# Moving the low-half split of the expert-input tables from GpSimd to VectorE during the scatter phase, with the one-hot batch loop re-tripped per token block

A Trainium2 kernel in raw Bass, reviewed for correctness before it was run.

## The reference

~~~python
import math
import jax, jax.numpy as jnp
from jax import lax
import numpy as np
D_MODEL = 1024
BATCH = 1
SEQ = 512
DEPTH = 1
CHUNK = 64
D_MIX = D_MODEL
D_POOL = D_MIX // 2
D_LRU = D_MIX - D_POOL
POOL_WINDOWS = (2, 4, 8, 16)
POOL_GROUPS = len(POOL_WINDOWS)
POOL_GW = D_POOL // POOL_GROUPS
LRU_HEADS = 8
LRU_HD = D_LRU // LRU_HEADS
CONV_W = 4
LRU_C = 8.0
PEER_HEADS = 8
PEER_NKEYS = 128
PEER_N = PEER_NKEYS * PEER_NKEYS
PEER_DKEY = 256
PEER_TOPK = 16
PEER_BLOCK = 128
LN_EPS = 1e-5
ALPHA = (2.0 * DEPTH) ** 0.25
BETA = (8.0 * DEPTH) ** -0.25
kernel_name = "hybrid_pool_rglru_peer_deepnorm_adaln"
def layer_norm(x, g, b):
    xf = x.astype(jnp.float32)
    mu = jnp.mean(xf, axis=-1, keepdims=True)
    var = jnp.mean(jnp.square(xf - mu), axis=-1, keepdims=True)
    y = (xf - mu) * lax.rsqrt(var + LN_EPS)
    return (y * g.astype(jnp.float32) + b.astype(jnp.float32)).astype(x.dtype)
def pool_mixer(p, w_grp, scale):
    B, S, _ = p.shape
    pf = p.astype(jnp.float32).reshape(B, S, POOL_GROUPS, POOL_GW)
    cs = jnp.cumsum(pf, axis=1)
    count = jnp.arange(1, S + 1, dtype=jnp.float32)
    outs = []
    for g, w in enumerate(POOL_WINDOWS):
        cg = cs[:, :, g]
        lag = jnp.pad(cg[:, :S - w], ((0, 0), (w, 0), (0, 0)))
        mean = (cg - lag) / jnp.minimum(count, float(w))[None, :, None]
        outs.append(mean - pf[:, :, g])
    y = jnp.stack(outs, axis=2).astype(p.dtype)
    y = jnp.einsum('bsgi,gij->bsgj', y, w_grp).reshape(B, S, D_POOL)
    return y * scale
def _lin_rec_combine(left, right):
    a1, b1 = left
    a2, b2 = right
    return a1 * a2, a2 * b1 + b2
def rglru_mixer(xr, yg, conv_w, conv_b, wa, ba, wx, bx, lam):
    B, S, _ = xr.shape
    xc = lax.conv_general_dilated(xr, conv_w, window_strides=(1,), padding=((CONV_W - 1, 0),),
                                  dimension_numbers=('NWC', 'WIO', 'NWC'),
                                  feature_group_count=D_LRU) + conv_b
    xh = xc.reshape(B, S, LRU_HEADS, LRU_HD)
    r = jax.nn.sigmoid(jnp.einsum('bshi,hij->bshj', xh, wa) + ba).reshape(B, S, D_LRU)
    i = jax.nn.sigmoid(jnp.einsum('bshi,hij->bshj', xh, wx) + bx).reshape(B, S, D_LRU)
    log_a = -LRU_C * jax.nn.softplus(-lam.astype(jnp.float32)) * r.astype(jnp.float32)
    a = jnp.exp(log_a)
    b = jnp.sqrt(-jnp.expm1(2.0 * log_a)) * (i * xc).astype(jnp.float32)
    _, h = lax.associative_scan(_lin_rec_combine, (a, b), axis=1)
    return h.astype(xr.dtype) * jax.nn.gelu(yg)
def peer(h, w_q, k1, k2, u, v):
    B, S, D = h.shape
    T = B * S
    half = PEER_DKEY // 2
    hf = h.reshape(T, D)
    q = (hf @ w_q).reshape(T, PEER_HEADS, PEER_DKEY).astype(jnp.float32)
    q = (q - jnp.mean(q, -1, keepdims=True)) * lax.rsqrt(jnp.var(q, -1, keepdims=True) + LN_EPS)
    s1 = jnp.einsum('thd,nd->thn', q[..., :half], k1.astype(jnp.float32))
    s2 = jnp.einsum('thd,nd->thn', q[..., half:], k2.astype(jnp.float32))
    v1, i1 = lax.top_k(s1, PEER_TOPK)
    v2, i2 = lax.top_k(s2, PEER_TOPK)
    cand = (v1[..., :, None] + v2[..., None, :]).reshape(T, PEER_HEADS, PEER_TOPK * PEER_TOPK)
    vs, j = lax.top_k(cand, PEER_TOPK)
    e = (jnp.take_along_axis(i1, j // PEER_TOPK, axis=-1) * PEER_NKEYS
         + jnp.take_along_axis(i2, j % PEER_TOPK, axis=-1))
    g = jax.nn.softmax(vs, axis=-1).astype(h.dtype)
    nb = T // PEER_BLOCK
    hk = PEER_HEADS * PEER_TOPK
    xb_all = hf.reshape(nb, PEER_BLOCK, D)
    eb_all = e.reshape(nb, PEER_BLOCK, hk)
    gb_all = g.reshape(nb, PEER_BLOCK, hk)
    def block(args):
        xb, eb, gb = args
        act = jax.nn.gelu(jnp.einsum('td,tkd->tk', xb, u[eb]))
        return jnp.einsum('tk,tkd->td', gb * act, v[eb])
    out = lax.map(block, (xb_all, eb_all, gb_all))
    return out.reshape(B, S, D)
def setup_inputs(seed: int = 0) -> dict:
    key = jax.random.key(seed)
    ks = jax.random.split(key, 32)
    f32 = jnp.float32
    D = D_MODEL
    L = DEPTH
    def nrm(k, shape, s):
        return jax.random.normal(k, shape, f32) * s
    gate_slots = jnp.repeat(jnp.array([0.0, 0.0, 1.0, 0.0, 0.0, 1.0], f32), D)
    a_c = jax.random.uniform(ks[15], (L, D_LRU), f32, 0.9, 0.999)
    a0 = a_c ** (1.0 / LRU_C)
    return {
        "x": nrm(ks[0], (BATCH, SEQ, D), 1.0),
        "c": nrm(ks[1], (BATCH, D), 1.0),
        "ln0_g": 1.0 + nrm(ks[2], (D,), 0.02),
        "ln0_b": nrm(ks[3], (D,), 0.02),
        "ada_w": nrm(ks[4], (L, D, 6 * D), 0.2 * D ** -0.5),
        "ada_b": gate_slots + nrm(ks[5], (L, 6 * D), 0.02),
        "w_in": nrm(ks[6], (L, D, D_POOL + 2 * D_LRU), D ** -0.5),
        "pool_w": nrm(ks[7], (L, POOL_GROUPS, POOL_GW, POOL_GW), POOL_GW ** -0.5),
        "pool_scale": 1.0 + nrm(ks[8], (L, D_POOL), 0.02),
        "conv_w": nrm(ks[9], (L, CONV_W, 1, D_LRU), CONV_W ** -0.5),
        "conv_b": nrm(ks[10], (L, D_LRU), 0.02),
        "lru_wa": nrm(ks[11], (L, LRU_HEADS, LRU_HD, LRU_HD), LRU_HD ** -0.5),
        "lru_ba": nrm(ks[12], (L, LRU_HEADS, LRU_HD), 0.02),
        "lru_wx": nrm(ks[13], (L, LRU_HEADS, LRU_HD, LRU_HD), LRU_HD ** -0.5),
        "lru_bx": nrm(ks[14], (L, LRU_HEADS, LRU_HD), 0.02),
        "lru_lambda": jnp.log(a0) - jnp.log1p(-a0),
        "w_out": nrm(ks[16], (L, D_MIX, D), BETA * D_MIX ** -0.5),
        "ln1_g": 1.0 + nrm(ks[17], (L, D), 0.02),
        "ln1_b": nrm(ks[18], (L, D), 0.02),
        "peer_wq": nrm(ks[19], (L, D, PEER_HEADS * PEER_DKEY), D ** -0.5),
        "peer_k1": nrm(ks[20], (L, PEER_NKEYS, PEER_DKEY // 2), (PEER_DKEY // 2) ** -0.5),
        "peer_k2": nrm(ks[21], (L, PEER_NKEYS, PEER_DKEY // 2), (PEER_DKEY // 2) ** -0.5),
        "peer_u": nrm(ks[22], (L, PEER_N, D), D ** -0.5),
        "peer_v": nrm(ks[23], (L, PEER_N, D), BETA),
        "ln2_g": 1.0 + nrm(ks[24], (L, D), 0.02),
        "ln2_b": nrm(ks[25], (L, D), 0.02),
    }
def reference(x, c, ln0_g, ln0_b, ada_w, ada_b, w_in, pool_w, pool_scale, conv_w, conv_b,
              lru_wa, lru_ba, lru_wx, lru_bx, lru_lambda, w_out, ln1_g, ln1_b,
              peer_wq, peer_k1, peer_k2, peer_u, peer_v, ln2_g, ln2_b):
    x = layer_norm(x, ln0_g, ln0_b)
    cond = jax.nn.silu(c)
    for l in range(DEPTH):
        mod = cond @ ada_w[l] + ada_b[l]
        sh1, sc1, g1, sh2, sc2, g2 = [m[:, None, :] for m in jnp.split(mod, 6, axis=-1)]
        h = x * (1.0 + sc1) + sh1
        z = h @ w_in[l]
        zp = z[..., :D_POOL]
        zx = z[..., D_POOL:D_POOL + D_LRU]
        zg = z[..., D_POOL + D_LRU:]
        y_pool = pool_mixer(zp, pool_w[l], pool_scale[l])
        y_lru = rglru_mixer(zx, zg, conv_w[l], conv_b[l], lru_wa[l], lru_ba[l],
                            lru_wx[l], lru_bx[l], lru_lambda[l])
        y = jnp.concatenate([y_pool, y_lru], axis=-1) @ w_out[l]
        x = layer_norm(ALPHA * x + g1 * y, ln1_g[l], ln1_b[l])
        h = x * (1.0 + sc2) + sh2
        y = peer(h, peer_wq[l], peer_k1[l], peer_k2[l], peer_u[l], peer_v[l])
        x = layer_norm(ALPHA * x + g2 * y, ln2_g[l], ln2_b[l])
    return x
_drawn_inputs = setup_inputs
def setup_inputs(seed=0):
    import zlib
    import numpy as np
    out = dict(_drawn_inputs(seed))
    spreads = {}
    factors = {'lru_ba': 19.445, 'lru_bx': 5.725, 'ln2_g': 8.167, 'ln2_b': 8.021, 'pool_scale': 2.791}
    for name, (base, spread) in spreads.items():
        noise = np.random.default_rng([zlib.crc32(name.encode()), seed]).standard_normal(out[name].shape)
        drawn = base * np.exp(spread * noise) if base else spread * noise
        out[name] = __import__('jax').numpy.asarray(drawn.astype(out[name].dtype))
    for name, factor in factors.items():
        out[name] = (out[name] * factor).astype(out[name].dtype)
    return out
~~~

## The kernel before

This version passed the check below.

Parts that the change does not touch are left out, as marked.

~~~python
from contextlib import ExitStack
import concourse.bass as bass
from concourse import mybir
from concourse.alu_op_type import AluOpType as ALU
F32 = mybir.dt.float32
F32R = mybir.dt.float32r
F16 = mybir.dt.float16
U32 = mybir.dt.uint32
ACT = mybir.ActivationFunctionType
AX = mybir.AxisListType
P = 128
D = 1024
KD = D // P
S = 512
TB = S // P
NMOD = 6
WINDOWS = (2, 4, 8, 16)
NG = len(WINDOWS)
CONV_W = 4
H = 8
DK = 256
NK = 128
K = 16
PICKS = H * K
CHUNK_C = 512
PIECES = ([("ada", j) for j in range(4)] + [("win", 1), ("ada", 4), ("ada", 5), ("win", 0), ("ada", 6), ("ada", 7)]
          + [("win", 2), ("ada", 8), ("ada", 9), ("wout", 0), ("wout", 1), ("ada", 10)]
          + [("wq", 0), ("ada", 11), ("wq", 1), ("wq", 2), ("wq", 3)])
GATE_PIECES = (4, 5, 10, 11)
SLOTS = 4
SLOT_OF = [n % SLOTS for n in range(len(PIECES) - 5)] + [0, 3, 1, 2, 3]
CAND_A = 4 * K
CAND = CAND_A + (K - 4) * 4
LN_EPS = 1e-5
ALPHA = 2.0 ** 0.25
LRU_C = 8.0
DROPPED = -3.0e38
PAD_P = max(WINDOWS)
PAD_C = 4
NT = NK
GT = 2
RT = 2 * GT
OUTS = 2 * TB
TOK = 2
PAIRS = 4
BATCH = PAIRS * TOK
BUFS = 4
STAGE_T = 64
NST = S // STAGE_T
T_TURN, T_RANK, T_SCATTER, T_STORE = 22, 24, 4 * TB, 8
T_EARLY = T_RANK + T_SCATTER + T_STORE
GATE_UP = 2.0 ** 15
COLS = {}
# ... lines 54 to 59 left out
NCOLS = _n
ROWS = ("ln0_g", "ln0_b", "ln1_g", "ln1_b", "ln2_g", "ln2_b", "gate1_b", "gate2_b")
FIN_POOL = 3
BANKS_X = (2, 3, 4, 5)
BANKS_H = (4, 5, 0, 1)
NZ = 12
Y_BANKS = 6
BANKS_RANK = (7, 1)
BANKS_SCATTER = (7, 6)
AT_SCORES = (6, 12)
AT_EXP = 20
C_ID, C_IOTA, C_ONE, C_MEAN, C_EPS, C_CNT = 0, P, 2 * P, 3 * P, 3 * P + 1, 3 * P + 2
NCONST = C_CNT + NG * PAD_P
# ... lines 73 to 79 left out
def build(nc, x, cols, rows, consts, ada_w, w_in, w_out, wq, pool_w, wa, wx, k1t, k2t, ut, v, out):
    ctx = ExitStack()
    with ctx:
        def sb(name, shape, dt=F32):
            return ctx.enter_context(nc.sbuf_tensor(name, shape, dt))
        def sem(name):
            return ctx.enter_context(nc.semaphore(name))
        gates = nc.dram_tensor("gates_dram", [NT // 2, P, NST, 2 * STAGE_T], F32, kind="Internal").ap()
        early = nc.dram_tensor("early_dram", [T_EARLY, P, S], F32, kind="Internal").ap()
        bank = [ctx.enter_context(nc.psum_tensor(f"bank{i}", [P, 512], F32)) for i in range(8)]
# ... lines 90 to 107 left out
        ARENA = 23552
        wbuf = before.enter_context(nc.sbuf_tensor("wbuf", [P, SLOTS * KD * CHUNK_C], F32))
        arena = before.enter_context(nc.sbuf_tensor("arena", [P, ARENA], F32))
        before.close()
        u_raw = sb("u_raw", [P, RT, KD, P])
        v_raw = sb("v_raw", [P, RT, D])
        early_in = sb("early_in", [P, RT, S])
# ... lines 115 to 118 left out
        w_full = sb("w_full", [P, GT, S])
        u_hi, u_lo = (sb(n, [P, GT, KD, P], F32R) for n in ("u_hi", "u_lo"))
        h_lo = sb("h_lo", [P, KD, S], F32R)
        gelu_out = sb("gelu_out", [P, GT, S])
# ... lines 123 to 153 left out
        AFTER_Z = (8192 + 5120)
# ... lines 155 to 166 left out
        key_of = tail[:, :key_words].bitcast(F16).rearrange("p (i t) -> p i t", t=TOK)
        hot_at = ([tail[:, key_words + n * hot_words:key_words + (n + 1) * hot_words] for n in range(BUFS)]
                  + [acc[:, n, :] for n in range(BUFS)])
        hot = [a.bitcast(F16).rearrange("p (n q i t) -> p n q i t", n=2, q=PAIRS, t=TOK) for a in hot_at]
        onehot = hot[:2] + hot[BUFS:BUFS + 2]
        gate = hot[2:BUFS] + hot[BUFS + 2:]
        wT = tail[:, key_words + BUFS * hot_words:key_words + BUFS * hot_words + S]
        iT, wThl = (arena[:, a:a + S].bitcast(F16).rearrange("p (b n t) -> p b n t", n=2, t=BATCH)
                    for a in (ARENA - 2 * S, ARENA - S))
        i1T, i2T, wTh, wTl = iT[:, :, 0], iT[:, :, 1], wThl[:, :, 0], wThl[:, :, 1]
        s_x = [sem(f"x_landed{n}") for n in range(TB)]
        s_piece = [sem(f"piece_landed{n}") for n in range(SLOTS)]
# ... lines 179 to 197 left out
        (s_hmean, s_centre, s_qmm, s_qev, s_smm, s_sev, s_routed, s_e1e2, s_qsd,
         s_shift, s_exp, s_wt, s_hot, s_scmm, s_scev) = (
            sem(n) for n in (
                "head_mean_ready", "wq_centred", "q_summed", "q_ready", "scores_summed", "scores_ready",
                "scores_ranked", "experts_ready",
                "q_sd_ready", "values_shifted", "exp_ready", "weights_ready",
                "onehots_ready", "scatter_bank_full", "scatter_bank_read"))
        s_hhi, s_hlo, s_uhi, s_ulo, s_vhi, s_vlo, s_whi, s_wlo, s_keyof = (
            sem(n) for n in ("h_hi_ready", "h_lo_ready", "u_hi_ready", "u_lo_ready", "v_hi_ready", "v_lo_ready",
                             "weighted_hi_ready", "weighted_lo_ready", "key_table_ready"))
# ... lines 208 to 212 left out
        s_wthi, s_wtlo = sem("weights_hi_ready"), sem("weights_lo_ready")
        s_onehot = sem("index_onehots_ready")
        s_cv, s_cl, s_cs, s_cf, s_ff = (sem(n) for n in ("vector_step", "route_step", "softmax_step",
                                                   "final_step", "final_stats"))
# ... lines 217 to 234 left out
        def weights(n):
# ... lines 236 to 239 left out
            return piece("wq", h // 2)[:, :, at:at + P]
        def of_batch(tables, n):
            return (tables[:, bass.ds(n, 1)].rearrange("p b n (q t) -> p (b n) q t", q=PAIRS).unsqueeze(3)
                    .to_broadcast([P, 2, PAIRS, P, TOK]))
        block = ctx.enter_context(nc.Block())
        @block.sync
        def _(sp):
# ... lines 247 to 255 left out
            def load_u(i, c):
                tile = i * RT + (c + RT)
                sp.wait_ge(s_ulo, i * RT + (c + 1))
                sp.dma_start(u_raw[:, c % RT:c % RT + 1], ut[bass.ds(tile, 1)]
                             .rearrange("a p k n -> p a k n")).then_inc(s_u[c % RT], 16)
            def store_early(i, c):
# ... lines 262 to 266 left out
            for s in range(RT):
                sp.dma_start(u_raw[:, s], ut[s]).then_inc(s_u[s], 16)
            with sp.Fori(0, T_RANK // RT) as i:
                for s in range(RT):
                    load_u(i, s)
                    store_early(i, s)
            with sp.Fori(0, TB) as i:
                for s in range(RT):
                    load_u(i, T_RANK + s)
                    if s % 2:
                        block_of = i * 2 + s // 2
                        sp.wait_ge(s_scev, i * (P // 4) + (4 + (s // 2 + 1) * STAGE_T // 4))
                        sp.dma_start(gates[:, :, bass.ds(block_of, 1), :].rearrange("g p a n -> p g a n"),
                                     stage[s // 2].rearrange("p (g j a) t -> p g a (j t)", j=2, a=1)
                                     ).then_inc(s_stage[s // 2], 16)
                    store_early(i, T_RANK + s)
            sp.wait_ge(s_stage[0], 16 * (TB + 1))
            for s in range(2):
                sp.dma_start(v_raw[:, s, :], v[s]).then_inc(s_v[s], 16)
            for s in range(T_STORE):
                load_u(0, T_RANK + T_SCATTER + s)
                store_early(0, T_RANK + T_SCATTER + s)
                if s < RT:
                    sp.dma_start(early_in[:, s, :], early[s]).then_inc(s_early[s], 16)
# ... lines 291 to 299 left out
            def load(i, with_u, with_early):
                for s in range(RT):
# ... lines 302 to 313 left out
                    if s % 2:
                        g = s // 2
                        sp.dma_start(gate_in[:, g:g + 1].rearrange("p a b j t -> p a (b j t)"),
                                     gates[bass.ds(pair, 1)].rearrange("a p b n -> p a (b n)")
                                     ).then_inc(s_g[g], 16)
            with sp.Fori(0, T_EARLY // RT - 1) as i:
                load(i, False, True)
            load(T_EARLY // RT - 1, False, False)
            with sp.Fori(T_EARLY // RT, NT // RT - 1) as i:
                load(i, True, False)
            for tb in range(TB):
# ... lines 325 to 328 left out
        def _(pool):
# ... lines 330 to 356 left out
            load_gate_bias("gate1_b")
            def lo_weights(n):
                pool.wait_ge(s_wthi, n + 1)
                pool.tensor_tensor(u_lo[:, n % 2], weights(n), u_hi[:, n % 2].bitcast(F32), ALU.subtract
                                   ).then_inc(s_wtlo, 1)
            lo_weights(0)
            lo_weights(1)
            for n in range(2 * TB):
                affine(0, n)
                lo_weights(n + 2)
            for n in range(2 * TB + 2, NZ):
                lo_weights(n)
            pool.wait_ge(s_x0, TB)
            load_rows("ln1_g", "ln1_b")
            pool.wait_ge(s_sig, 8)
            for c in range(4):
                pool.tensor_tensor(gi[:, c, :], gi[:, c, :], xc[:, c, :], ALU.mult).then_inc(s_ix, 1)
            def centre(h):
                pool.wait_ge(s_hmean, h + 1)
                w = piece("wq", h // 2)[:, :, (h % 2) * DK:(h % 2 + 1) * DK]
                pool.tensor_tensor(w, w, hmean[:, h, :].unsqueeze(2).to_broadcast([P, KD, DK]), ALU.add
                                   ).then_inc(s_centre, 1)
            centre(0)
            pool.wait_ge(s_ymm, 2 * TB)
            pool.wait_ge(s_yres, 2 * TB)
            load_gate_bias("gate2_b")
            pool.dma_start(keys[:, 0, :], k1t).then_inc(s_keys, 16)
            pool.dma_start(keys[:, 1, :], k2t).then_inc(s_keys, 16)
            lo_weights(NZ)
            lo_weights(NZ + 1)
            for h in range(1, H):
                centre(h)
                lo_weights(NZ + 2 * h)
                lo_weights(NZ + 2 * h + 1)
            def split_u(i, c):
                pool.wait_ge(s_uhi, i * RT + (c + 1))
                pool.tensor_tensor(u_lo[:, c % GT], u_raw[:, c % RT], u_hi[:, c % GT].bitcast(F32), ALU.subtract
                                   ).then_inc(s_ulo, 1)
            def split_v(s, n):
                pool.wait_ge(s_vhi, n + 1)
                pool.tensor_tensor(v_lo[:, s, :], v_raw[:, s, :], v_hi[:, s, :].bitcast(F32), ALU.subtract
                                   ).then_inc(s_vlo, 1)
            split_u(0, 0)
            split_u(0, 1)
            pool.wait_ge(s_wtlo, NZ + 2 * H)
            for n in range(2 * TB):
                split_u(0, GT + n)
                affine(1, n)
            pool.wait_ge(s_x0, 2 * TB)
            load_rows("ln2_g", "ln2_b")
            with pool.Fori(2 * TB // RT, T_RANK // RT - 1) as i:
                for s in range(RT):
                    split_u(i, GT + s)
            for n in range(T_RANK - RT, T_RANK - 1):
                split_u(0, GT + n)
            with pool.Fori(0, TB) as i:
                for step in range(RT):
                    split_u(i, T_RANK + GT - 1 + step)
            pool.wait_ge(s_scmm, 4 + S // 4)
            pool.memset(acc[:, :, :], 0.0).then_inc(s_zacc, 1)
            for n in range(T_EARLY - T_STORE - 1, T_EARLY):
                if n == T_EARLY - GT:
                    for s in range(GT):
                        split_v(s, s)
                split_u(0, GT + n)
            with pool.Fori(0, NT // RT - 1) as i:
                for c in range(GT, GT + RT):
                    split_v(c % RT, i * RT + c)
            for n in range(NT - GT, NT):
                split_v(n % RT, n)
            pool.wait_ge(s_rows, 96)
            for tb in range(FIN_POOL):
                pool.wait_ge(s_fnorm, tb + 1)
                pool.tensor_tensor(xt[:, tb, :], xt[:, tb, :], row_g[:, :], ALU.mult).then_inc(s_fing, 1)
                pool.wait_ge(s_fing, tb + 1)
                pool.tensor_tensor(xt[:, tb, :], xt[:, tb, :], row_b[:, :], ALU.add).then_inc(s_fin[tb], 1)
        @block.scalar
        def _(act):
            act.dma_start(col[:, :], cols).then_inc(s_col, 16)
            act.dma_start(cst[:, :], consts).then_inc(s_cst, 16)
            act.wait_ge(s_col, 16)
            act.wait_ge(s_cst, 16)
            act.activation(silu_c, vec("c"), ACT.Silu).then_inc(s_silu, 1)
            act.wait_ge(s_absl, 1)
            act.activation(t4[2], t4[0], ACT.Exp, scale=-1.0).then_inc(s_expl, 1)
            def root_of_variance(nth):
                for tb in range(TB):
                    act.wait_ge(s_aggr, TB * nth + tb + 1)
                    act.activation(sd[:, tb:tb + 1], mv[:, tb, 1:2], ACT.Sqrt, bias=eps).then_inc(s_sd, 1)
            def modulate(nth, banks, scale, bias):
                act.wait_ge(s_sc, nth + 1)
                for k in range(KD):
                    act.wait_ge(s_tr, KD * nth + k + 1)
                    act.activation(h_hi[:, k, :], bank[banks[k % len(banks)]][:, :], ACT.Identity,
                                   bias=bias[:, k:k + 1], scale=scale[:, k:k + 1]).then_inc(s_hhi, 1)
            def hi_weights(n):
                if n < NZ:
                    wait_piece(act, "win", win_order[n // 4])
                    if n >= 2:
                        act.wait_ge(s_zmm, n - 1)
                else:
                    m = n - NZ
                    act.wait_ge(s_centre, m // 2 + 1)
                    if m >= 2:
                        act.wait_ge(s_qmm, m - 1)
                act.activation(u_hi[:, n % 2], weights(n), ACT.Copy).then_inc(s_wthi, 1)
            root_of_variance(0)
            hi_weights(0)
            modulate(0, BANKS_X, scale1, bias1)
            hi_weights(1)
            act.wait_ge(s_zero, 4)
            for n in range(12):
                dst = (zx[:, n % 4, PAD_C:], zp[:, n % 4, PAD_P:], zg[:, n % 4, :])[n // 4]
                act.wait_ge(s_zmm, n + 1)
                act.activation(dst, bank[n % 2][:, :], ACT.Copy).then_inc(s_zev, 1)
# ... lines 472 to 516 left out
            def hi_u(i, c):
                act.wait_ge(s_u[c % RT], i * 16 + 16 * (c // RT + 1))
                if c >= GT or not isinstance(i, int):
                    act.wait_ge(s_amm, i * RT + (c - (GT - 1)))
                act.activation(u_hi[:, c % GT], u_raw[:, c % RT], ACT.Copy).then_inc(s_uhi, 1)
            def early_gelu(i, c, banks):
                act.wait_ge(s_amm, i * RT + (c + 1))
# ... lines 524 to 551 left out
            for n, (dst, scale) in enumerate(((i1T, 1.0), (i2T, 1.0), (wT[:, 0:S // 2], GATE_UP),
                                              (wT[:, S // 2:], GATE_UP))):
                act.wait_ge(s_scmm, n + 1)
                src_at = slice(0, S) if n < 2 else slice((n - 2) * S // 2, (n - 1) * S // 2)
                made = bank[n][:, src_at]
                if n < 2:
                    made = made.rearrange("p (b t) -> p b t", t=BATCH)
                act.activation(dst, made, ACT.Copy, scale=scale).then_inc(s_scev, 1)
            for n in range(T_TURN, T_RANK):
                early_gelu(0, n, BANKS_SCATTER)
            with act.Fori(0, TB) as i:
                for s in range(RT):
                    b = s // 2
                    if s % 2 == 0:
                        act.wait_ge(s_stage[b], i * 16 + 16)
                    for q in range(8):
                        act.wait_ge(s_scmm, i * (P // 4) + (4 + s * 8 + q + 1))
                        at = (s % 2) * 32 + 4 * q
                        dst = stage[b][:, :, at:at + 4].rearrange("p i t -> p t i")
                        act.activation(dst, bank[q % 4][:, :].rearrange("p (t i) -> p t i", t=4), ACT.Copy,
                                       scale=1.0 / GATE_UP).then_inc(s_scev, 1)
                    early_gelu(i, T_RANK + s, BANKS_SCATTER)
            def hi_v(s, landed, free):
                act.wait_ge(s_v[s], landed)
# ... lines 576 to 578 left out
            for n in range(T_STORE):
                early_gelu(0, T_RANK + T_SCATTER + n, BANKS_SCATTER)
                if n == T_STORE - 3:
                    act.wait_ge(s_stage[1], 16 * (TB + 1))
# ... lines 583 to 605 left out
            group(0, 1, False, False, False, False)
            with act.Fori(1, T_EARLY // RT - 1) as i:
                group(i, 0, False, False, False, False)
                group(i, 1, False, False, False, False)
            group(T_EARLY // RT - 1, 0, False, False, False, False)
            group(T_EARLY // RT - 1, 1, False, True, True, False)
            with act.Fori(T_EARLY // RT, NT // RT - 1) as i:
                group(i, 0, False, True, True, False)
                group(i, 1, False, True, True, False)
# ... lines 615 to 622 left out
        def _(pe):
# ... lines 624 to 652 left out
            for n in range(12):
# ... lines 654 to 656 left out
                for k in range(KD):
                    if n == 0:
                        pe.wait_ge(s_hlo, k + 1)
                    mm = thrice(bank[n % 2][:, :], k, KD, ((u_hi[:, n % 2, k, :], u_lo[:, n % 2, k, :]),
                                                           (h_hi[:, k, :], h_lo[:, k, :])))
                mm.then_inc(s_zmm, 1)
# ... lines 663 to 701 left out
            def queries(par, h, first):
                for half in range(2):
# ... lines 704 to 706 left out
                    for k in range(KD):
                        if first:
                            pe.wait_ge(s_hlo, KD + k + 1)
                        mm = thrice(bank[half][:, :], k, KD, ((u_hi[:, half, k, :], u_lo[:, half, k, :]),
                                                              (h_hi[:, k, :], h_lo[:, k, :])))
                    mm.then_inc(s_qmm, 1)
# ... lines 713 to 744 left out
            def expert_inputs(i, c, b, free, chunks=range(KD)):
                if 0 in chunks:
                    pe.wait_ge(s_ulo, i * RT + (c + 1))
                    if free is not None:
                        pe.wait_ge(s_act, free)
                for k in chunks:
                    mm = thrice(bank[b][:, :], k, KD, ((u_hi[:, c % GT, k, :], u_lo[:, c % GT, k, :]),
                                                       (h_hi[:, k, :], h_lo[:, k, :])))
                if KD - 1 in chunks:
                    mm.then_inc(s_amm, 1)
            pe.wait_ge(s_qev, 2 * H)
            for c in range(RT):
                if c == GT:
                    scores(1, H - 1, False, static_at(H - 1))
                expert_inputs(0, c, BANKS_RANK[c % GT], c - (GT - 1) if c >= GT else None)
            with pe.Fori(1, T_TURN // RT) as i:
                for c in range(RT):
                    expert_inputs(i, c, BANKS_RANK[c % GT], i * RT + (c - (GT - 1)))
# ... lines 763 to 767 left out
            for n, (m, blocks) in enumerate(((e1, range(TB)), (e2, range(TB)), (wt, range(TB // 2)),
# ... lines 769 to 771 left out
                for tb in blocks:
                    mm = pe.transpose(bank[n][:, tb * P:(tb + 1) * P], m[:, tb, :], ident)
                mm.then_inc(s_scmm, 1)
            def scatter(i, step):
                for q in range(4):
                    n, b = step * 2 + q // 2, (step * 2 + q // 2) % BUFS
                    pe.wait_ge(s_hot, i * (P // BATCH) + (n + 1))
                    pe.wait_ge(s_scev, i * (P // 4) + (step * 4 + q + 1))
                    for t in range(4):
                        pair, at = divmod(4 * (q % 2) + t, TOK)
                        pe.matmul(bank[q][:, t * P:(t + 1) * P], onehot[b][:, 1, pair, :, at],
                                  gate[b][:, 0, pair, :, at], start=True, stop=False)
                        mm = pe.matmul(bank[q][:, t * P:(t + 1) * P], onehot[b][:, 1, pair, :, at],
                                       gate[b][:, 1, pair, :, at], start=False, stop=True)
                    mm.then_inc(s_scmm, 1)
            for c in range(T_TURN, T_RANK):
                expert_inputs(0, c, BANKS_SCATTER[c % GT], c - (GT - 1))
            with pe.Fori(0, TB) as i:
                for step in range(2 * RT):
                    scatter(i, step)
                    c = T_RANK + step // 2
                    expert_inputs(i, c, BANKS_SCATTER[c % GT], i * RT + (c - (GT - 1)),
                                  range((step % 2) * KD // 2, (step % 2 + 1) * KD // 2))
            for c in range(T_RANK + T_SCATTER, T_EARLY):
                expert_inputs(0, c, BANKS_SCATTER[c % GT], c - (GT - 1))
            def values(o, n, first, slots, j0=0, total=GT):
# ... lines 798 to 819 left out
            group(0, 1, False, False)
            with pe.Fori(1, T_EARLY // RT - 1) as i:
                group(i, 0, False, False)
                group(i, 1, False, False)
            group(T_EARLY // RT - 1, 0, False, False)
            pe.wait_ge(s_scev, 4 + S // 4)
            group(T_EARLY // RT - 1, 1, False, True)
            with pe.Fori(T_EARLY // RT, NT // RT - 1) as i:
                group(i, 0, False, True)
                group(i, 1, False, True)
# ... lines 830 to 843 left out
        def _(ve):
# ... lines 845 to 851 left out
            def normalise(nth, tb):
# ... lines 853 to 855 left out
                ve.tensor_scalar(xt[:, tb, :], xt[:, tb, :], mv[:, tb, 0:1], rstd[:, tb:tb + 1],
                                 ALU.subtract, ALU.mult).then_inc(s_ln, 1)
            def partial_modulation(j):
                n = ada_order.index(j)
# ... lines 860 to 889 left out
            def low_input(nth, banks, scale, bias):
                ve.wait_ge(s_part, len(ada_order) if nth else 4)
                ve.wait_ge(s_sc, nth + 1)
                for k in range(KD):
# ... lines 894 to 896 left out
                    ve.wait_ge(s_h, KD * nth + k + 1)
                    ve.tensor_tensor(h_lo[:, k, :], hT[:, k, :], h_hi[:, k, :].bitcast(F32), ALU.subtract
                                     ).then_inc(s_hlo, 1)
            ve.wait_ge(s_col, 16)
# ... lines 901 to 956 left out
            for g, w in enumerate(WINDOWS):
                b = bufs[g + 1][:, g, PAD_P:]
                last = ve.scalar_tensor_tensor(out=b, in0=b, scalar=1.0 / w, in1=zp[:, g, PAD_P:],
                                               op0=ALU.mult, op1=ALU.subtract)
            link(last)
            for g in range(NG):
                ve.tensor_tensor(bufs[g + 1][:, g, PAD_P:2 * PAD_P], ramp[:, g, :], zp[:, g, PAD_P:2 * PAD_P],
                                 ALU.subtract).then_inc(s_pooly, 1)
            partial_modulation(8)
            partial_modulation(9)
# ... lines 967 to 1023 left out
            normalise(1, TB - 1)
            def top_k(parts, step, done=None):
                for val, idx, data in parts:
                    last = ve.max(val[:, 0:8], data)
                step(last)
                for val, idx, data in parts:
                    ve.max_index(idx[:, 0:8], val[:, 0:8], data)
                for val, idx, data in parts:
                    last = ve.match_replace(data, val[:, 0:8], data, DROPPED)
                step(last)
                for val, idx, data in parts:
                    last = ve.max(val[:, 8:16], data)
                step(last)
                for val, idx, data in parts:
                    last = ve.max_index(idx[:, 8:16], val[:, 8:16], data)
# ... lines 1039 to 1043 left out
            def route(par, h, chain):
                def step(ins):
                    chain.link(ins)
                    ve.sem_inc(s_turn, 1)
                ve.wait_ge(s_sev, h * 2 + 2)
                ve.sem_inc(s_turn, 1)
                last = top_k([(s_val[:, half, tb, :], s_pos[:, half, tb, :].bitcast(U32),
                               s_all[:, par, tb, half * NK:(half + 1) * NK])
                              for tb in range(TB) for half in range(2)], step)
                last.then_inc(s_routed, 1)
                ve.wait_ge(s_routed, h + 1)
                ve.tensor_copy(s_posf, s_pos.bitcast(U32))
                ve.tensor_tensor(cand[:, :, 0:CAND_A].rearrange("p t (a b) -> p t a b", a=4),
                                 s_val[:, 0, :, 0:4].unsqueeze(3).to_broadcast([P, TB, 4, K]),
                                 s_val[:, 1, :, :].unsqueeze(2).to_broadcast([P, TB, 4, K]), ALU.add)
                step(ve.tensor_tensor(cand[:, :, CAND_A:].rearrange("p t (a b) -> p t a b", a=K - 4),
                                      s_val[:, 0, :, 4:].unsqueeze(3).to_broadcast([P, TB, K - 4, 4]),
                                      s_val[:, 1, :, 0:4].unsqueeze(2).to_broadcast([P, TB, K - 4, 4]), ALU.add))
                step(top_k([(c_val[:, tb, :], c_idx[:, tb, :].bitcast(U32), cand[:, tb, :]) for tb in range(TB)], step))
                ve.tensor_copy(vs[:, :, bass.ds(h * K, K)], c_val)
                ve.tensor_scalar(dci[0], ci, 2, None, ALU.logical_shift_right)
                ve.tensor_scalar(dci[1], ci, 4, None, ALU.logical_shift_right)
                ve.tensor_scalar(dci[2], ci, 12, None, ALU.bitwise_and)
                step(ve.tensor_scalar(dci[3], ci, 3, None, ALU.bitwise_and))
                ve.scalar_tensor_tensor(out=ka, in0=dci[0], scalar=-12.0, in1=dci[1], op0=ALU.add, op1=ALU.max)
                step(ve.scalar_tensor_tensor(out=low, in0=ci, scalar=float(CAND_A), in1=dci[2],
                                             op0=ALU.is_lt, op1=ALU.mult))
                step(ve.tensor_tensor(kb, low, dci[3], ALU.add))
                ve.tensor_tensor(eq_b, kb.unsqueeze(2).to_broadcast([P, TB * K, K]), iota16, ALU.is_equal)
                step(ve.tensor_tensor(eq_a, ka.unsqueeze(2).to_broadcast([P, TB * K, K]), iota16, ALU.is_equal))
                ea = eq_a.rearrange("p (t j) a -> p t j a", t=TB)
                eb = eq_b.rearrange("p (t j) a -> p t j a", t=TB)
                ve.tensor_tensor(ea, ea, s_posf[:, 0].unsqueeze(2).to_broadcast([P, TB, K, K]), ALU.mult)
                step(ve.tensor_tensor(eb, eb, s_posf[:, 1].unsqueeze(2).to_broadcast([P, TB, K, K]), ALU.mult))
                ve.tensor_reduce(e1[:, :, bass.ds(h * K, K)], ea, AX.X, ALU.add)
                ve.tensor_reduce(e2[:, :, bass.ds(h * K, K)], eb, AX.X, ALU.add).then_inc(s_e1e2, 1)
            low_input(1, BANKS_H, scale2, bias2)
            add_gate_row(1)
            for j in range(1, 4):
                wait_piece(ve, "wq", j)
                link(head_means(j))
                scaled_means(j)
            with ve.Fori(0, H // 2) as i:
                chain = Chain(ve, s_cl, i, 2 * STEPS_ROUTE)
                route(0, i * 2, chain)
                route(1, i * 2 + 1, chain)
                assert chain.n == 2 * STEPS_ROUTE, chain.n
            link = Chain(ve, s_cs).link
            ve.wait_ge(s_qsd, 1)
            link(ve.reciprocal(pk[:, 1, :], pk[:, 0, :]))
            v4 = vs.rearrange("p t (h k) -> p t h k", h=H)
            w4 = wt.rearrange("p t (h k) -> p t h k", h=H)
            full = [P, TB, H, K]
            link(ve.tensor_tensor(v4, v4, pk[:, 1, :].rearrange("p (h t) -> p t h", h=H).unsqueeze(3).to_broadcast(full),
                                  ALU.mult))
            ve.tensor_tensor(w4, v4, v4[:, :, :, 0:1].to_broadcast(full), ALU.subtract).then_inc(s_shift, 1)
            ve.tensor_copy(key_of, iota.unsqueeze(2).to_broadcast([P, P, TOK]))
            ve.wait_ge(s_exp, 1)
            link(ve.tensor_reduce(pk[:, 2, :].rearrange("p (t h) -> p t h", t=TB), v4, AX.X, ALU.add))
            link(ve.reciprocal(pk[:, 3, :], pk[:, 2, :]))
            ve.tensor_tensor(w4, v4, pk[:, 3, :].rearrange("p (t h) -> p t h", t=TB).unsqueeze(3).to_broadcast(full),
                             ALU.mult).then_inc(s_wt, 1)
            ve.wait_ge(s_scev, 4)
            for b in range(2):
                ve.sem_inc(s_stage[b], 16)
            wT_b = wT.rearrange("p (b t) -> p b t", t=BATCH)
            ve.tensor_copy(wTh, wT_b).then_inc(s_keyof, 1)
            ve.wait_ge(s_keyof, 1)
            ve.tensor_tensor(wTl, wT_b, wTh, ALU.subtract).then_inc(s_keyof, 1)
            ve.wait_ge(s_keyof, 2)
            both = [P, 2, PAIRS, P, TOK]
            def index_onehots(i, m):
                if m >= BUFS or not isinstance(i, int):
                    ve.wait_ge(s_scmm, i * (2 * BUFS) + (4 + 2 * (m - BUFS + 1)))
                ve.tensor_tensor(onehot[m % BUFS], key_of.unsqueeze(1).unsqueeze(1).to_broadcast(both),
                                 of_batch(iT, i * BUFS + m), ALU.is_equal).then_inc(s_onehot, 1)
            def gate_onehots(i, m):
                ve.wait_ge(s_onehot, i * BUFS + (m + 1))
                ve.tensor_tensor(gate[m % BUFS], onehot[m % BUFS][:, 0:1].to_broadcast(both),
                                 of_batch(wThl, i * BUFS + m), ALU.mult).then_inc(s_hot, 1)
            def batches(i):
                for m in range(0, BUFS, 2):
                    index_onehots(i, m)
                    index_onehots(i, m + 1)
                    gate_onehots(i, m)
                    gate_onehots(i, m + 1)
            batches(0)
            with ve.Fori(1, S // (BUFS * BATCH)) as i:
                batches(i)
            def split_u(i, c):
                ve.wait_ge(s_uhi, i * RT + (c + 1))
                ve.tensor_tensor(u_lo[:, c % GT], u_raw[:, c % RT], u_hi[:, c % GT].bitcast(F32), ALU.subtract
                                 ).then_inc(s_ulo, 1)
            def weigh(i, c, is_early, free):
                s, j, n = c % RT, c % GT, i * RT + c
                if is_early:
                    ve.wait_ge(s_early[s], i * 16 + 16 * (c // RT + 1))
                else:
                    ve.wait_ge(s_act, n + 1)
                g = c // GT
                ve.wait_ge(s_g[g % 2], i * 16 + 16 * (g // 2 + 1))
                made = (early_in[:, s, :] if is_early else gelu_out[:, j, :])
                ve.tensor_tensor(w_full[:, j, :].rearrange("p (b t) -> p b t", b=NST),
                                 made.rearrange("p (b t) -> p b t", b=NST), gate_in[:, g % 2, :, j, :], ALU.mult
                                 ).then_inc(s_w, 1)
                if free is not None:
                    ve.wait_ge(s_vmm, free)
                ve.wait_ge(s_w, n + 1)
                ve.tensor_copy(w_hi[:, s, :], w_full[:, j, :]).then_inc(s_whi, 1)
                ve.wait_ge(s_whi, n + 1)
                ve.tensor_tensor(w_lo[:, s, :], w_full[:, j, :], w_hi[:, s, :].bitcast(F32), ALU.subtract
                                 ).then_inc(s_wlo, 1)
            def add_up(o, n):
                ve.wait_ge(s_vmm, n + 1)
                part = acc[:, o // 2, (o % 2) * 512:(o % 2 + 1) * 512]
                ve.tensor_tensor(part, part, bank[4 + o % 4][:, :], ALU.add).then_inc(s_acc, 1)
            def group(i, g2, first, is_early, ahead, last):
                g = i * 2 + g2
                if not first:
                    ve.wait_ge(s_acc, g * OUTS)
                for j in range(GT):
                    if not last:
                        c = (g2 + 1) * GT + j
                        weigh(i, c, is_early, None if first else g * OUTS)
                        if ahead:
                            split_u(i, c + GT)
                    for o in range(j * OUTS // GT, (j + 1) * OUTS // GT):
                        add_up(o, g * OUTS + o)
            ve.wait_ge(s_scmm, 4 + S // 4)
            for j in range(GT):
                weigh(0, j, True, None)
            ve.wait_ge(s_zacc, 1)
            ve.wait_ge(s_ulo, T_EARLY + GT)
            group(0, 0, True, True, False, False)
            group(0, 1, False, True, False, False)
            with ve.Fori(1, T_EARLY // RT - 1) as i:
                group(i, 0, False, True, False, False)
                group(i, 1, False, True, False, False)
            group(T_EARLY // RT - 1, 0, False, True, False, False)
            group(T_EARLY // RT - 1, 1, False, False, True, False)
            with ve.Fori(T_EARLY // RT, NT // RT - 1) as i:
                group(i, 0, False, False, True, False)
                group(i, 1, False, False, True, False)
            last_sum = (NT // GT - 2) * OUTS
            ve.wait_ge(s_acc, last_sum)
            ve.wait_ge(s_rowg, 4)
            ve.wait_ge(s_x0, 2 * TB)
            ve.wait_ge(s_rows, 96)
# ... lines 1192 to 1226 left out
STEPS_ROUTE = 13
def constants():
    import numpy as np
    a = np.zeros((P, NCONST), np.float32)
    a[:, C_ID:C_ID + P] = np.eye(P)
# ... lines 1232 to 1239 left out
def kernel(x, c, ln0_g, ln0_b, ada_w, ada_b, w_in, pool_w, pool_scale, conv_w, conv_b,
           lru_wa, lru_ba, lru_wx, lru_bx, lru_lambda, w_out, ln1_g, ln1_b,
           peer_wq, peer_k1, peer_k2, peer_u, peer_v, ln2_g, ln2_b):
    import numpy as np
    import concourse.bacc as bacc
    from concourse.bass_utils import run_bass_kernel_spmd
    def chunks(a):
# ... lines 1247 to 1264 left out
    ins = {n: nc.dram_tensor(n + "_dram", a.shape, F32, kind="ExternalInput").ap() for n, a in arrays.items()}
    out = nc.dram_tensor("out_dram", (S, D), F32, kind="ExternalOutput").ap()
# ... lines 1267 to 1271 left out
~~~

## The change

While the routing weights are scattered into gates, the low halves of sixteen `u` tiles were made by GpSimd. The change gives those tiles to VectorE, which makes one after every fourth one-hot batch. The batch loop now runs one trip per token block (16 batches), so a trip contains exactly four splits. `s_ulo` is handed from GpSimd to VectorE and back with two explicit waits.

~~~diff
--- before.py
+++ after.py
@@ -408,12 +408,10 @@
                 for s in range(RT):
                     split_u(i, GT + s)
             for n in range(T_RANK - RT, T_RANK - 1):
                 split_u(0, GT + n)
-            with pool.Fori(0, TB) as i:
-                for step in range(RT):
-                    split_u(i, T_RANK + GT - 1 + step)
             pool.wait_ge(s_scmm, 4 + S // 4)
+            pool.wait_ge(s_ulo, T_RANK + T_SCATTER + 1)
             pool.memset(acc[:, :, :], 0.0).then_inc(s_zacc, 1)
             for n in range(T_EARLY - T_STORE - 1, T_EARLY):
                 if n == T_EARLY - GT:
                     for s in range(GT):
@@ -1111,30 +1109,33 @@
             ve.wait_ge(s_keyof, 1)
             ve.tensor_tensor(wTl, wT_b, wTh, ALU.subtract).then_inc(s_keyof, 1)
             ve.wait_ge(s_keyof, 2)
             both = [P, 2, PAIRS, P, TOK]
+            def split_u(i, c):
+                ve.wait_ge(s_uhi, i * RT + (c + 1))
+                ve.tensor_tensor(u_lo[:, c % GT], u_raw[:, c % RT], u_hi[:, c % GT].bitcast(F32), ALU.subtract
+                                 ).then_inc(s_ulo, 1)
             def index_onehots(i, m):
                 if m >= BUFS or not isinstance(i, int):
-                    ve.wait_ge(s_scmm, i * (2 * BUFS) + (4 + 2 * (m - BUFS + 1)))
+                    ve.wait_ge(s_scmm, i * (P // 4) + (4 + 2 * (m - BUFS + 1)))
                 ve.tensor_tensor(onehot[m % BUFS], key_of.unsqueeze(1).unsqueeze(1).to_broadcast(both),
-                                 of_batch(iT, i * BUFS + m), ALU.is_equal).then_inc(s_onehot, 1)
+                                 of_batch(iT, i * (P // BATCH) + m), ALU.is_equal).then_inc(s_onehot, 1)
             def gate_onehots(i, m):
-                ve.wait_ge(s_onehot, i * BUFS + (m + 1))
+                ve.wait_ge(s_onehot, i * (P // BATCH) + (m + 1))
                 ve.tensor_tensor(gate[m % BUFS], onehot[m % BUFS][:, 0:1].to_broadcast(both),
-                                 of_batch(wThl, i * BUFS + m), ALU.mult).then_inc(s_hot, 1)
+                                 of_batch(wThl, i * (P // BATCH) + m), ALU.mult).then_inc(s_hot, 1)
             def batches(i):
-                for m in range(0, BUFS, 2):
+                for m in range(0, P // BATCH, 2):
                     index_onehots(i, m)
                     index_onehots(i, m + 1)
                     gate_onehots(i, m)
                     gate_onehots(i, m + 1)
+                    if m % BUFS == BUFS - 2:
+                        split_u(i, T_RANK + GT - 1 + m // BUFS)
+            ve.wait_ge(s_ulo, T_RANK + 1)
             batches(0)
-            with ve.Fori(1, S // (BUFS * BATCH)) as i:
+            with ve.Fori(1, TB) as i:
                 batches(i)
-            def split_u(i, c):
-                ve.wait_ge(s_uhi, i * RT + (c + 1))
-                ve.tensor_tensor(u_lo[:, c % GT], u_raw[:, c % RT], u_hi[:, c % GT].bitcast(F32), ALU.subtract
-                                 ).then_inc(s_ulo, 1)
             def weigh(i, c, is_early, free):
                 s, j, n = c % RT, c % GT, i * RT + c
                 if is_early:
                     ve.wait_ge(s_early[s], i * 16 + 16 * (c // RT + 1))
~~~

## The check

The check is the build for the chip, then a run in the instruction-level simulator with its race detector on. The run must end, and the outputs must be finite and agree with the reference within bounds. The ways it can end:

A. it passes
B. a data race: two accesses to the same memory (SBUF, PSUM or DRAM) that nothing orders, a PSUM bank conflict among them
C. a semaphore race: a wait that different increments can meet, or an increment or clear that is not ordered with a wait and can change what the wait sees
D. deadlock or hang: instructions wait on each other for ever, whether the build finds the cycle, the simulator stops, or the run times out
E. NaN or inf turns up in an output or on the way
F. wrong values: finite, but they differ from the reference by more than the check allows
G. a read of memory that was never written or still holds another tile's data, or an access out of bounds
H. the build refuses the kernel: no space, an operand or instruction that the hardware rules do not allow, or a check of the builder such as low-precision accumulation
I. the chip stops the program with an error

## The review, before the run

Constants used below: T_RANK = 24, T_SCATTER = 16, T_EARLY = 48, GT = 2, RT = 4, BUFS = 4, P // BATCH = 16, P // 4 = 32.

**Tile coverage.**
- GpSimd splits tiles 0–1, then 2–9, then 10–21 (`Fori(2, 5)`), then 22–24. That is 25 increments of `s_ulo`.
- VectorE calls `split_u(i, T_RANK + GT - 1 + m // BUFS)` at m = 2, 6, 10, 14. Tile 25 + 4i + m // 4 over i = 0..3 gives tiles 25–40, which brings the count to 41.
- GpSimd resumes at n = 39, which is tile 41, and ends at tile 49, count 50. VectorE's later `wait_ge(s_ulo, T_EARLY + GT)` is also 50.
- No tile is missing or doubled. Since 4i is even and a multiple of RT, the static `c % GT` and `c % RT` pick the right slots.

**`s_ulo` with two incrementing engines.** This is the main semaphore-race suspect.
- `ve.wait_ge(s_ulo, T_RANK + 1)` waits for 25, so all GpSimd increments precede VectorE's first.
- `pool.wait_ge(s_ulo, T_RANK + T_SCATTER + 1)` waits for 41, so VectorE's sixteen precede GpSimd's tile 41.
- The waits in PE (`expert_inputs`) and SP (`load_u`) therefore see one total order.

**Rewritten one-hot counts.** With N = 16i + m:
- The new `s_scmm` wait is 32i + 2m − 2 = 2N − 2, the same as the old formula, and equals 4 + 2(N − 3), meaning batch N − 4 has been scattered.
- `s_onehot` waits for N + 1, and PE's `s_hot` wait is `i * (P // BATCH) + (n + 1)`.
- The largest `of_batch` index is 3·16 + 15 = 63 of 64.
- `m % BUFS` still names the right buffer because 16 is a multiple of 4.
- The static first trip skips the wait only for m < 4. The smallest wait value inside the loop is 30.

**Deadlock from putting the split in VectorE's program order.** This place deserves the least trust, because VectorE feeds PE's scatter and now also waits on ACT. `early_gelu`'s body is partly omitted; the counts imply that it performs `hi_u` of tile c + 2.
- The split of tile 25 + k comes after batch 4k + 3. It waits for `hi_u(25 + k)`, issued around `early_gelu(23 + k)`.
- For k = 0 that is before ACT's scatter loop.
- For k ≥ 1, ACT must have evacuated batches up to 4k − 1, and PE must have finished tile 23 + k. VectorE has already made batches up to 4k + 3.
- PE's tile 23 + k needs a low half that VectorE made at k − 2, or that GpSimd made.
- Example k = 1: tile 26 waits for batches 0–3 and tile 24. PE reaches both without batch 8 and without tile 26.
- For step σ = 4i + s, SP's load of tile 28 + σ needs the split of tile 24 + σ. ACT needs that load only at step σ + 2.
- ACT's stage wait needs SP's step σ − 3.
- The initial wait for 25 needs `hi_u(24)`, around `early_gelu(22)`. PE runs tiles 22 and 23 before the first `scatter`, so no one-hot is required. No cycle was found.

**Buffers in flight.**
- `u_lo` slot reuse: VectorE waits `s_uhi`; `hi_u(c)` waits `s_amm` for tile c − 2, so PE has finished reading that slot.
- `u_raw`: `load_u` overwrites a slot only after `s_ulo` for the tile there. Its arrival reaches VectorE through ACT's `s_u` wait and `s_uhi`.
- `u_hi`: it is overwritten after PE's matmul, which itself waited on `s_ulo`.
- `acc` shares bytes with the one-hot buffers. The memset still waits `s_scmm` for 4 + S // 4 = 132, and the added `s_ulo` wait also carries ACT's progress through VectorE.

**Same-engine hazards.** The Trainium skill's VectorE page warns that a same-engine read-after-write needs a semaphore. The split shares no operand with the neighbouring one-hot instructions, and `gate_onehots` keeps its `s_onehot` wait.

**Operands and numerics.** The moved `split_u` is the same VectorE instruction already used for tiles from 50 on: two fp32 SBUF inputs starting at partition 0 and an F32R output. The subtraction is unchanged. No PSUM operand is added. The longer loop body has more register-computed waits and offsets, but PE's scatter loop already carries a similar number of computed waits.

Chances: A 92%, B 2%, C 1.5%, D 2%, E 0.3%, F 0.7%, G 0.5%, H 0.8%, I 0.2%.

Forecast: A.

## The result

The version passed the check. It also gave the right result on a Trainium2 chip.

## An earlier try

An earlier version of this change failed with a semaphore race:

~~~text
SemaphoreRace: DVE (I-5643) increments semaphore 184:u_lo_ready from 25 to 26 and is not ordered after PE (I-3144)'s wait for it >= 25, which can be met by Pool (I-679) (incremented it to 25) and also by this update: on hardware the wait may pass after either.
~~~

From that version to this one:

~~~diff
--- before.py
+++ after.py
@@ -404,18 +404,19 @@
                 affine(1, n)
             pool.wait_ge(s_x0, 2 * TB)
             load_rows("ln2_g", "ln2_b")
             with pool.Fori(2 * TB // RT, T_RANK // RT - 1) as i:
                 for s in range(RT):
                     split_u(i, GT + s)
             for n in range(T_RANK - RT, T_RANK - 1):
                 split_u(0, GT + n)
             pool.wait_ge(s_scmm, 4 + S // 4)
+            pool.wait_ge(s_ulo, T_RANK + T_SCATTER + 1)
             pool.memset(acc[:, :, :], 0.0).then_inc(s_zacc, 1)
             for n in range(T_EARLY - T_STORE - 1, T_EARLY):
                 if n == T_EARLY - GT:
                     for s in range(GT):
                         split_v(s, s)
                 split_u(0, GT + n)
             with pool.Fori(0, NT // RT - 1) as i:
                 for c in range(GT, GT + RT):
                     split_v(c % RT, i * RT + c)
@@ -1124,18 +1125,19 @@
                                  of_batch(wThl, i * (P // BATCH) + m), ALU.mult).then_inc(s_hot, 1)
             def batches(i):
                 for m in range(0, P // BATCH, 2):
                     index_onehots(i, m)
                     index_onehots(i, m + 1)
                     gate_onehots(i, m)
                     gate_onehots(i, m + 1)
                     if m % BUFS == BUFS - 2:
                         split_u(i, T_RANK + GT - 1 + m // BUFS)
+            ve.wait_ge(s_ulo, T_RANK + 1)
             batches(0)
             with ve.Fori(1, TB) as i:
                 batches(i)
             def weigh(i, c, is_early, free):
                 s, j, n = c % RT, c % GT, i * RT + c
                 if is_early:
                     ve.wait_ge(s_early[s], i * 16 + 16 * (c // RT + 1))
                 else:
                     ve.wait_ge(s_act, n + 1)
~~~

## Which parts matter

Each of these was run through the same check:

- the change without its part at lines 412 to 416 (from `with pool.Fori(0, TB) as i:`) of the kernel before: failed with a data race ("RaceCondition: Single-core race (core 0) / WRITE(u_lo) without proper synchronization with prior op WRITE(u_lo) which is Pool instruction #108, but this WRITE is only synchronized with Pool instructions through #107. / Prior Instruction I-690 :  PL TensorTensor wait:S[u_hi_ready]>=R[Pool_tmp_687] out=[dt.float32r@u_lo_set+1024:[[2048, 128], [1, 1024]]] in=[dt.float32@u_raw_set+1024:[[4096, 128], [1, 1024]], dt.float32@u_hi_set+1024:[[2048, 128], [1, 1024]]] op=AluOpType.subtract  update:S[u_lo_ready]++1")
- the change without its part at lines 1130 to 1136 (from `batches(0)`) of the kernel before: was refused by the build ("IndexError: For AP AP { tensor: Py(0x7f35d593db20), offset: Int(45056), ap: BoxedI64Pairs([[47104, 128], [16, 64], [8, 2], [1, 8]]), const_val: None, runtime_checks: RuntimeChecks(None), dep_tracking_offset: None }, index DynSlice(start=RuntimeValue(val=BinaryOp(left=RuntimeValue(val=RegisterHandles(handles=(RegisterHandle(name="DVE_DVE___fori_5691_i_snap_5694", engine=DVE),)), min_val=1, max_val=15, guaranteed_mod_val=0, out_of_modulus=1), right=RuntimeValue(val=16, min_val=16, max_val=16, guaranteed_mod_val=0, out_of_modulus=16), op=mult), min_val=16, ")

## Why

**Two engines now count on one semaphore.** GpSimd makes tiles 0–24 and brings `s_ulo` to 25. VectorE makes tiles 25–40 and brings it to 41. GpSimd then continues from tile 41. The semaphore only counts, so the increments that bring it to 25 have to be those of the first 25 tiles.

`ve.wait_ge(s_ulo, T_RANK + 1)` secures this at the first handover. The data dependencies alone do not.
- The split of tile 25 waits for `s_uhi` ≥ 26.
- `hi_u` for tile 25 waits for `s_amm` ≥ 24, that is, for PE to finish tile 23.
- Tile 23 needs only 24 increments of `s_ulo`, so GpSimd's increment for tile 24 may still be outstanding.

If VectorE's increment arrived first, PE's wait for tile 24 could pass without that tile's low half.

The earlier try had neither wait and failed here. Its message says that PE's wait for ≥ 25 could be met by GpSimd's increment or by VectorE's.

**The handover back.** `pool.wait_ge(s_ulo, T_RANK + T_SCATTER + 1)` waits for 41. The older `pool.wait_ge(s_scmm, 4 + S // 4)` does not cover it. The last scatter needs VectorE's 64th gate, but the split of tile 40 stands after that gate in VectorE's code. `hi_u` for tile 41 requires only tile 39 to be finished on PE. By the code, GpSimd's increment for tile 41 could otherwise have supplied the count of 41 that PE takes for tile 40. The version with only this wait missing was not run; the earlier try lacked both waits, and its message names the first handover.

**The old owner has to stop.** The run without the part at lines 412 to 416 kept GpSimd's `with pool.Fori(0, TB) as i:` beside VectorE's new splits; that part also holds the added `pool.wait_ge(s_ulo, T_RANK + T_SCATTER + 1)`, which stands after the loop. Two engines then wrote the same `u_lo` slots, and the detector reported an unsynchronised WRITE after a GpSimd WRITE. The deletion is therefore part of the correctness of the move.

**The loop bound and the strides have to change together.** A trip now holds 16 batches, so `with ve.Fori(1, TB) as i:` reaches at most batch 3·16 + 15 = 63 of 64. The run without the part at lines 1130 to 1136 kept the bound `S // (BUFS * BATCH)` = 16. Its index grew as 16 times a counter of up to 15, and the build refused it with an `IndexError`.

With N = 16i + m, the `s_scmm` wait is 32i + 2m − 2 = 2N − 2, as before. The `s_onehot` wait is N + 1, as before. A stride left at the old value in one of these waits would make it too weak in later trips; that was not run.

**Buffers.** 4i is a multiple of RT, so the static `c % GT` and `c % RT` name the right slots. `hi_u` waits for PE to finish tile c − 2 before it refills `u_hi`. VectorE's `s_uhi` wait then also protects the `u_lo` slot that PE was reading.

**Progress.** VectorE now waits for ACT between one-hot batches. In VectorE's code the split of tile 25 stands after batch 3, so PE can scatter batches 0–3 without it. The passing run shows that the simulated program ends.

**Not settled.** No run separates the two added waits. The body of `early_gelu` is largely left out, so the place of each `hi_u` in ACT's stream is inferred. Nothing shown measures whether the move saves time.

## On a chip

The version also gave the right result on a Trainium2 chip, so the simulator pass was borne out there. The speed stays open: the Trainium skill's SBUF page says that a VectorE instruction with two SBUF inputs contends with a GpSimd instruction that reads SBUF, and no timing is shown.

## The review in hindsight

The forecast was right. The deciding step was the section "`s_ulo` with two incrementing engines", which counted 25 GpSimd increments before VectorE's first and 41 before GpSimd resumes, and tied both boundaries to the new waits. The earlier try confirms that the first boundary is a real hazard: without the waits, PE's wait for 25 had two possible sources.

There is one real gap. The review showed that the waits suffice but not why they are needed. It did not follow `s_uhi` back through `s_amm` to see that the data dependencies can leave one increment outstanding at each handover. It gave its least trust to the deadlock question, while the earlier try of this same change had failed at the semaphore handover. The arithmetic on the batch counts was exact, and its bound of 63 out of 64 is the limit that the run with the old loop bound broke.

## What to carry to other kernels

When work that increments a counting semaphore moves to another engine, make the new engine wait for the old one's full count before its first increment, and check the handover back in the same way. A data dependency may cover all but the last increment, so count what it really implies. Remove the old producer in the same change, and when a loop gets a new trip size, recompute its bound together with every index and wait stride.
